# A change to a kernel

A Trainium2 kernel in Tile for eight cores. Each change is traced through the code before it is run; then its result is given, and at the end why.

## The inputs

From the reference program:

~~~python
D_MODEL = 1024
BATCH = 1
SEQ = 128
DEPTH = 1
DEC_BATCH = 1
DEC_SEQ = 512
PAST_LEN = 128
GRID_W = 64
N_DIFF_HEADS = 4
DIFF_HEAD_DIM = 64
ATT_WIDTH = N_DIFF_HEADS * 2 * DIFF_HEAD_DIM
N_FOURIER_GROUPS = 4
FOURIER_GROUP_DIM = 128
FOURIER_WIDTH = N_FOURIER_GROUPS * FOURIER_GROUP_DIM
MIX_WIDTH = ATT_WIDTH + FOURIER_WIDTH
IN_WIDTH = 3 * ATT_WIDTH + FOURIER_WIDTH
ROPE_BASE = 10000.0
Q_BLOCK = 128
N_PEER_HEADS = 8
PEER_KEY_DIM = 256
N_KEYS = 128
N_EXPERTS = N_KEYS * N_KEYS
PEER_TOPK = 16
TOKEN_BLOCK = 128
EPS = 1e-6
kernel_name = "hybrid_diffattn_fnet_peer_dit_step"
_drawn_inputs = setup_float32
def setup_float32(seed: int = 0) -> dict:
    key = jax.random.key(0)
    ks = jax.random.split(key, 24)
    f32 = jnp.float32
    nrm = lambda k, shp, sc: jax.random.normal(k, shp, f32) * sc
    D = D_MODEL
    cshape = (DEC_BATCH, DEPTH, PAST_LEN, N_DIFF_HEADS, 2 * DIFF_HEAD_DIM)
    return {
        "x_prompt": nrm(ks[0], (BATCH, SEQ, D), 1.0),
        "x_sample": nrm(ks[1], (DEC_BATCH, DEC_SEQ, D), 1.0),
        "cache_k": nrm(ks[2], cshape, 1.0),
        "cache_v": nrm(ks[3], cshape, 1.0),
        "c": nrm(ks[4], (DEC_BATCH, D), 1.0),
        "c_ctx": nrm(ks[5], (D,), 1.0),
        "w_mod": nrm(ks[6], (DEPTH, D, 6 * D), D ** -0.5),
        "b_mod": nrm(ks[7], (DEPTH, 6 * D), 0.01),
        "norm1_g": 1.0 + nrm(ks[8], (DEPTH, D), 0.05),
        "w_in": nrm(ks[9], (DEPTH, D, IN_WIDTH), D ** -0.5),
        "lam_q1": nrm(ks[10], (DEPTH, DIFF_HEAD_DIM), 0.1),
        "lam_k1": nrm(ks[11], (DEPTH, DIFF_HEAD_DIM), 0.1),
        "lam_q2": nrm(ks[12], (DEPTH, DIFF_HEAD_DIM), 0.1),
        "lam_k2": nrm(ks[13], (DEPTH, DIFF_HEAD_DIM), 0.1),
        "subln_g": 1.0 + nrm(ks[14], (DEPTH, 2 * DIFF_HEAD_DIM), 0.05),
        "w_fourier": nrm(ks[15], (DEPTH, N_FOURIER_GROUPS, FOURIER_GROUP_DIM, FOURIER_GROUP_DIM), FOURIER_GROUP_DIM ** -0.5),
        "w_out": nrm(ks[16], (DEPTH, MIX_WIDTH, D), MIX_WIDTH ** -0.5),
        "norm2_g": 1.0 + nrm(ks[17], (DEPTH, D), 0.05),
        "w_query": nrm(ks[18], (DEPTH, D, N_PEER_HEADS * PEER_KEY_DIM), D ** -0.5),
        "sub_keys": nrm(ks[19], (DEPTH, N_PEER_HEADS, 2, N_KEYS, PEER_KEY_DIM // 2), (PEER_KEY_DIM // 2) ** -0.5),
        "expert_u": nrm(ks[20], (DEPTH, N_EXPERTS, D), D ** -0.5),
        "expert_v": nrm(ks[21], (DEPTH, N_EXPERTS, D), 0.5),
        "final_g": 1.0 + nrm(ks[22], (D,), 0.05),
    }
def setup_float32(seed=0):
    import zlib
    import numpy as np
    out = dict(_drawn_inputs(seed))
    spreads = {}
    factors = {'lam_q1': 5.712}
    for name, (base, spread) in spreads.items():
        noise = np.random.default_rng([zlib.crc32(name.encode()), seed]).standard_normal(out[name].shape)
        drawn = base * np.exp(spread * noise) if base else spread * noise
        out[name] = __import__('jax').numpy.asarray(drawn.astype(out[name].dtype))
    for name, factor in factors.items():
        out[name] = (out[name] * factor).astype(out[name].dtype)
    return out
def setup_inputs():
    return {k: jnp.asarray(v).astype(jnp.bfloat16) for k, v in setup_float32(0).items()}
~~~

## The kernel

This version passes the check below. Parts that the changes do not touch are left out, as marked.

~~~python
import numpy as np
import concourse.bass as bass
from concourse import mybir
from concourse.kernels.custom_comms.mesh import tile_mesh_einops_device
BF = mybir.dt.bfloat16
F32 = mybir.dt.float32
I32 = mybir.dt.int32
U16 = mybir.dt.uint16
A = mybir.AluOpType
ACT = mybir.ActivationFunctionType
AX = mybir.AxisListType
ALL = [list(range(8))]
EPS = 1e-6
LAM_INIT = 0.2
# ... lines 15 to 29 left out
def _tables():
# ... lines 31 to 36 left out
    rope = np.stack([np.cos(ang).T, np.sin(ang).T], 0)
    rope = np.concatenate([rope, rope], axis=1)
# ... lines 39 to 49 left out
    t1 = np.arange(128)
# ... lines 51 to 56 left out
    pq = np.arange(64) // 4
    ones = np.ascontiguousarray((pq[:, None] == pq[None, :]).astype(np.float32) / 1024.0)
    return _bf(rope), _bf(const), _bf(dft), _bf(dfp), _bf(iota), ones
def kernel(tc, ins, outs):
# ... lines 61 to 63 left out
    d_const = nc.inline_tensor(const_np, name="c_const")
# ... lines 65 to 73 left out
    V, S, G, T, SP = nc.vector, nc.scalar, nc.gpsimd, nc.tensor, nc.sync
    ET = mybir.EngineType
    def act(out, in_, func, **k):
        return S.activation(out, in_, func, **k)
    def gate(dma, after):
        tc.add_manual_dep(dma.ins, after.ins.name, mybir.DependencyInfo(mybir.DependencyClass.Sync, mybir.DependencyReason.DATA), reason="order loads behind an exchange")
    import contextlib
    es = contextlib.ExitStack()
    with es:
        pers = es.enter_context(tc.sbuf_pool(name="pers", bufs=1))
        psA = es.enter_context(tc.psum_pool(name="psA", bufs=2))
        psB = es.enter_context(tc.psum_pool(name="psB", bufs=4))
        es.enter_context(tc.manual_schedule(engines={ET.PE, ET.Activation, ET.DVE, ET.SP}))
        def big(name):
            return psA.tile([128, 2, 512], F32, name=name, tag="big")
        def small(shape, dt, name):
            return psB.tile(shape, dt, name=name, tag="small")
        UT = pers.tile([128, 8, 2048], BF, name="UT", tag="ut")
        big32 = pers.tile([128, 16, 1024], BF, name="big32", tag="wq")
        WQ = big32[:].rearrange("p (d a) c -> p d (a c)", a=2)
        cst = pers.tile([128, 512], BF, name="cst")
        ident = cst[:, 0:128]
        rotm = cst[:, 128:256]
        cdm = cst[:, 256:384]
        nsd = cst[:, 384:512]
        skT = pers.tile([128, 16, 128], BF, name="skT")
        modall = pers.tile([128, 48, 2], F32, name="modall")
        vecT = pers.tile([128, 31], F32, name="vecT")
        g2c = pers.tile([64, 3, 256], BF, name="g2c")
        ones4 = pers.tile([64, 64], F32, name="ones4")
        x1 = pers.tile([80, 1024], F32, name="x1")
        nhalf = pers.tile([128, 1], F32, name="nhalf")
# ... lines 106 to 111 stand in the diff
            V.tensor_scalar(tmp, ss, 1.0 / n, EPS, op0=A.mult, op1=A.add)
            G.tensor_tensor(out, tmp, nhalf[0:out.shape[0], :], op=A.pow)
        with tc.sbuf_pool(name="front", bufs=1) as fr, tc.sbuf_pool(name="fr2", bufs=2) as fr2:
            f0cm = tc.sbuf_pool(name="f0", bufs=1)
            f0 = f0cm.__enter__()
# ... lines 117 to 123 stand in the diff
            xsm = xs[bass.ds(sh * 256, 256), :].rearrange("(a p) d -> p a d", p=128)
# ... lines 125 to 140 stand in the diff
            SP.dma_start(out=xt[:, 3, :], in_=xso[:, 1])
            wi = fr.tile([128, 8, 4, 128], BF, name="wi")
            wiv = ins["w_in"][0].rearrange("(a p) (f h c) -> p a f h c", p=128, f=4, h=4)
            wi_dma = []
            for f in (1, 0, 2, 3):
                wi_dma.append(SP.dma_start(out=wi[:, :, f, :], in_=wiv[:, :, f, bass.ds(hh, 1), :].rearrange("p a h c -> p a (h c)")))
            rp = fr.tile([128, 2, 512], BF, name="rp")
            rpv = d_rope[:, :, :].rearrange("k p t -> p k t")
            SP.dma_start(out=rp[:, :, 0:256], in_=rpv[:, :, bass.ds(sh * 256, 256)])
            SP.dma_start(out=rp[:, :, 256:512], in_=rpv[:, :, bass.ds(oh * 256, 256)])
            ck = fr.tile([128, 128], BF, name="ck")
            cv = fr.tile([128, 128], BF, name="cv")
            SP.dma_start(out=ck[:], in_=ins["cache_k"][0, 0, :, 0, :])
            SP.dma_start(out=cv[:], in_=ins["cache_v"][0, 0, :, 0, :])
            lq = f0.tile([128, 4, 64], BF, name="lq")
            for i, n in enumerate(("lam_q1", "lam_k1", "lam_q2", "lam_k2")):
                SP.dma_start(out=lq[:, i, :], in_=ins[n][0:1, :].partition_broadcast(128))
            wf = fr.tile([128, 128], BF, name="wf")
            SP.dma_start(out=wf[:], in_=ins["w_fourier"][0, 0])
            DT = fr.tile([128, 4, 2, 256], BF, name="DT")
            SP.dma_start(out=DT[:, 0:2], in_=d_dft[bass.ds(sh, 1), bass.ds(sh * 256, 256)].rearrange("o (a p) k t -> p (o a) (k t)", p=128))
            SP.dma_start(out=DT[:, 2:4], in_=d_dft[bass.ds(sh, 1), bass.ds(oh * 256, 256)].rearrange("o (a p) k t -> p (o a) (k t)", p=128))
# ... lines 163 to 168 left out
            for a in range(0, 8, 2):
                SP.dma_start(out=big32[:, a:a + 2, :], in_=uv[:, a:a + 2, :])
            for a in range(8):
                SP.dma_start(out=UN[8 + a], in_=uv[:, 8 + a, :])
            xo = fr.tile([80, 1024], BF, name="xo")
            skn = fr.tile([128, 16, 128], BF, name="skn")
            V.memset(nhalf[:], -0.5)
            G.iota(io4[:], pattern=[[0, 4], [1, 128]], base=0, channel_multiplier=0)
            th = f0.tile([128, 2, 8], F32, name="th")
            act(th[:], cc[:], ACT.Tanh, scale=0.5)
            V.tensor_scalar(th[:], th[:], 0.5, 0.5, op0=A.mult, op1=A.add)
            sf = f0.tile([128, 2, 8], F32, name="sf")
            V.tensor_tensor(sf[:], th[:], cc[:], op=A.mult)
            sc = f0.tile([128, 8, 4], BF, name="sc")
            scv = sc[:].rearrange("p j c -> p c j")
            V.tensor_copy(scv[:, 0:2], sf[:])
            V.tensor_tensor(scv[:, 2:4], sf[:], scv[:, 0:2], op=A.subtract)
            xT = fr.tile([128, 8, 768], BF, name="xT")
            ss = fr.tile([128, 5], F32, name="ss")
            rs = fr.tile([128, 5], F32, name="rs")
            rt = fr.tile([128, 5], F32, name="rt")
            cols = {0: (0, 128), 1: (128, 256), 2: (384, 512), 3: (512, 640), 4: (256, 384)}
# ... lines 191 to 200 stand in the diff
                for d in range(8):
                    T.transpose(pt[:, d, :], xn[:, d * 128:(d + 1) * 128], ident)
                XN[t] = pt
# ... lines 204 to 215 stand in the diff
            pm = small([128, 6, 4], F32, "pmod")
            for ct in range(6):
                for j in range(8):
                    T.matmul(pm[:, ct, :], wm[:, j, ct * 128:(ct + 1) * 128], sc[:, j, :], start=(j == 0), stop=(j == 7))
            modc = f0.tile([128, 12], F32, name="modc")
            mc3 = modc[:].rearrange("p (a c) -> p a c", c=2)
            V.tensor_tensor(mc3, pm[:, :, 0:2], vecT[:, 16:22].unsqueeze(2).broadcast_to([128, 6, 2]), op=A.add)
# ... lines 223 to 252 stand in the diff
            S.copy(kT[:, 0:128], pck[:])
            V.tensor_tensor(lj[:], lqv[:, :, 0, :], lqv[:, :, 1, :], op=A.mult)
            V.tensor_reduce(ld[:], lj[:], axis=AX.X, op=A.add)
            act(ld[:], ld[:], ACT.Exp)
            V.tensor_scalar(lam[:], ld[:, 0:1], ld[:, 1:2], LAM_INIT, op0=A.subtract, op1=A.add)
# ... lines 258 to 276 stand in the diff
            def vf(t):
                a, b = cols[t]
                lo = 256 if t < 4 else 128
                pvf = small([128, 512], F32, "pvf")
                for d in range(8):
                    T.matmul(pvf[:, lo:512], hT[:, d, a:b], wi3[:, d, lo:512], start=(d == 0), stop=(d == 7))
                S.copy(vfs[:, t, :], pvf[:, 256:512])
                if t == 4:
                    S.copy(kvp[:], pvf[0:64, 128:384])
            def utile(a, eng):
                pu = small([128, 8, 128], BF, "pu")
                for d in range(8):
                    T.transpose(pu[:, d, :], UN[a][:, d * 128:(d + 1) * 128], ident)
                (V.tensor_copy if eng == "v" else S.copy)(UT[:, :, a * 128:a * 128 + 128], pu[:])
            sb = fr.tile([128, 8, 2, 40], BF, name="sb")
            NQ = {0: 128, 1: 128, 2: 64}
# ... lines 293 to 295 left out
            MX, EE, ZZ, RR, PS, WT, PO, AN, SO, RO, TM = ({} for _ in range(11))
            for i in range(3):
                MX[i] = fr.tile([128, 2], F32, name=f"mx{i}")
# ... lines 299 to 301 left out
                RO[i] = fr.tile([128, 1], F32, name=f"ro{i}")
# ... lines 303 to 320 left out
            def sexp(i, m):
                p = PS[i, m, "v"]
                n = NQ[i]
                e = fr2.tile([128, 640], BF, name=f"e{m}")
                ev = e[0:n, 0:NK[i]]
                if len(p.shape) == 3:
                    ev = ev.rearrange("p (a b) -> p a b", a=2)
                act(ev, p, ACT.Exp, bias=MX[i][0:n, m:m + 1], accum_out=ZZ[i][0:n, m:m + 1])
                EE[i, m] = e
            def sw(i):
                n, k = NQ[i], NK[i]
                V.reciprocal(RR[i][0:n, :], ZZ[i][0:n, :])
                V.tensor_scalar(RR[i][0:n, 1:2], RR[i][0:n, 1:2], lam[0:n, :], None, op0=A.mult)
                e0, e1 = EE[i, 0][0:n, 0:k], EE[i, 1][0:n, 0:k]
                V.tensor_scalar(e1, e1, RR[i][0:n, 1:2], None, op0=A.mult)
                V.scalar_tensor_tensor(e1, e0, RR[i][0:n, 0:1], e1, op0=A.mult, op1=A.subtract)
            def sT(i):
                n, k = NQ[i], NK[i]
                nb = k // 128
                pw = small([128, 5, 128], BF, "pw")
                for b in range(nb):
                    T.transpose(pw[:, b, 0:n], EE[i, 1][0:n, b * 128:(b + 1) * 128], cst[0:n, 0:n])
                wT = fr2.tile([128, 5, 128], BF, name="wT")
                S.copy(wT[:, 0:nb, 0:n], pw[:, 0:nb, 0:n])
                WT[i] = wT
            def spv(i):
                n, nb = NQ[i], NK[i] // 128
                po = small([128, 128], F32, "po")
                for b in range(nb):
# ... lines 350 to 383 stand in the diff
            sexp(2, 1)
            vf(0)
            scores(0, 0)
            smax(0, 0)
# ... lines 388 to 409 stand in the diff
            T.matmul(pcd[:, 1, :], nsd, wf[:], start=True, stop=True)
            pf = small([128, 512], F32, "pf")
            for t in range(4):
                T.matmul(pf[:], vfs[:, t, 128:256], DT[:, t].rearrange("p a b -> p (a b)"), start=(t == 0), stop=(t == 3))
            spv(0)
            S.copy(cdw[:], pcd[:])
            sT(1)
            fc = fr.tile([128, 512], BF, name="fc")
            S.copy(fc[:], pf[:])
            pfp = small([128, 128], F32, "pfp")
# ... lines 420 to 425 stand in the diff
            T.matmul(pfo[:, 0:256], cdw[:, 1, :], fc[:, 256:512], start=False, stop=True)
            T.matmul(pfo[:, 256:320], cdw[:, 0, :], fcp[:, 0:64], start=True, stop=False)
            T.matmul(pfo[:, 256:320], cdw[:, 1, :], fcp[:, 64:128], start=False, stop=True)
            sout(2)
            sout(0)
# ... lines 431 to 436 stand in the diff
            f1 = f1cm.__enter__()
            wo = f1.tile([128, 8, 1024], BF, name="wo")
            wov = ins["w_out"][0].rearrange("(a p) c -> p a c", p=128)
            for a in range(0, 8, 2):
                SP.dma_start(out=wo[:, a:a + 2, :], in_=wov[:, a:a + 2, :])
            for s_ in range(2):
                for b in range(2):
                    SP.dma_start(out=xo[32 * s_ + 16 * b:32 * s_ + 16 * b + 16, :], in_=xs[bass.ds(pid * 16 + (256 * s_ + 128 * b), 16), :])
                SP.dma_start(out=xo[64 + 8 * s_:72 + 8 * s_, :], in_=xp[bass.ds(pid * 8 + 64 * s_, 8), :])
            skd = SP.dma_start(out=skn[:].rearrange("p a b -> p (a b)"), in_=ins["sub_keys"][0].rearrange("h p (a b) k -> (h p a) (b k)", b=16))
            gate(skd, sblast)
            SP.dma_start(out=ones4[:], in_=d_ones[:, :])
            wqv = ins["w_query"][0].rearrange("(a p) c -> p a c", p=128)
            for d in range(4, 8):
                SP.dma_start(out=WQ[:, d, :], in_=wqv[:, d, :])
            rv = f1.tile([128, 8, 2, 40], BF, name="rv")
            tile_mesh_einops_device(tc, rv[:].rearrange("p r k t -> p r (k t)"), sb[:].rearrange("p r k t -> p r (k t)"), rearrange="R p S f -> S p R f", replica_groups=ALL)
            g1row = f1.tile([80, 1024], BF, name="g1row")
            gex = f1.tile([128, 8, 80], BF, name="gex")
            gex2 = f1.tile([128, 2, 3, 16, 4], BF, name="gex2")
            A2 = f1.tile([128, 8, 2], F32, name="A2")
            A2e = f1.tile([128, 8, 80], F32, name="A2e")
            B2e = f1.tile([128, 8, 80], F32, name="B2e")
            G.tensor_scalar(A2[:], modall[:, 32:40, :], 1.0, None, op0=A.add)
            G.tensor_tensor(A2[:], A2[:], vecT[:, 8:16].unsqueeze(2).broadcast_to([128, 8, 2]), op=A.mult)
            def expand(dst, src):
                G.tensor_copy(dst[:, :, 0:64], src[:, :, 1:2].broadcast_to([128, 8, 64]))
                G.tensor_copy(dst[:, :, 64:80], src[:, :, 0:1].broadcast_to([128, 8, 16]))
            expand(gex[:], modall[:, 16:24, :])
            expand(A2e[:], A2[:])
            expand(B2e[:], modall[:, 24:32, :])
            for b in range(2):
# ... lines 469 to 481 stand in the diff
            mvp = mixT[:, :, 64:80].rearrange("p (k h) (s t) -> p k h s t", k=2, s=2)
            for k in range(2):
# ... lines 484 to 511 stand in the diff
            ph = small([128, 8, 80], BF, "ph")
            for d in range(8):
                T.transpose(ph[:, d, :], xh[:, d * 128:(d + 1) * 128], cst[0:80, 0:80])
            h2f = f1.tile([128, 8, 80], F32, name="h2f")
            V.tensor_tensor(h2f[:, 0:5], ph[:, 0:5], A2e[:, 0:5], op=A.mult)
            for d in range(5, 8):
                act(h2[:, d, 0:64], ph[:, d, 0:64], ACT.Identity, scale=A2[:, d, 1:2], bias=modall[:, 24 + d, 1:2])
                act(h2[:, d, 64:80], ph[:, d, 64:80], ACT.Identity, scale=A2[:, d, 0:1], bias=modall[:, 24 + d, 0:1])
            V.tensor_tensor(h2[:, 0:5], h2f[:, 0:5], B2e[:, 0:5], op=A.add)
# ... lines 521 to 537 stand in the diff
            pe = rcm.__enter__()
            rcm2 = tc.sbuf_pool(name="pe2", bufs=2, reuse_waits="tile")
            pe2 = rcm2.__enter__()
            VV = p0.tile([128, 16, 1024], BF, name="VV")
# ... lines 542 to 555 stand in the diff
                for k in lists:
                    V.max(dst[:, k, 0:8], src[:, k, :])
                for k in lists:
                    V.match_replace(wrk[:, k, :], dst[:, k, 0:8], src[:, k, :], low)
                for k in lists:
                    V.max(dst[:, k, 8:16], wrk[:, k, :])
            for g in range(4):
                pss = small([128, 512], F32, "pss")
                for i in range(4):
                    T.matmul(pss[0:80, i * 128:(i + 1) * 128], qTs[:, g * 4 + i, :], skT[:, g * 4 + i, :], start=True, stop=True)
                V.scalar_tensor_tensor(s_sb[:, g * 4:g * 4 + 4, :].rearrange("p a b -> p (a b)").bitcast(I32), pss[0:80, :].bitcast(I32), -128, io4[:], op0=A.bitwise_and, op1=A.bitwise_or)
                top2(v16, s_sb, s_sb, -3.0e38, range(4 * g, 4 * g + 4))
            ac = pers.tile([128, 16, 640], BF, name="ac", tag="wq")
            def u_step(e):
                pu2 = big("pu2")
                for hf in range(2):
# ... lines 572 to 578 stand in the diff
            fi = pe.tile([80, 8, 2, 16], F32, name="fi")
            V.tensor_copy(fi[:].rearrange("p a b c -> p (a b c)"), ii[:])
            V.tensor_scalar(fi[:, :, 0, :], fi[:, :, 0, :], 128.0, 128.0, op0=A.mult, op1=A.add)
            v4 = v16[:].rearrange("p (h b) r -> p h b r", b=2)
            cand = pe.tile([80, 8, 54], F32, name="cand")
            code = pe.tile([80, 8, 54], F32, name="code")
            for (i0, ni, nj, o) in ((0, 1, 16, 0), (1, 1, 8, 16), (2, 2, 5, 24), (4, 4, 3, 34), (8, 8, 1, 46)):
                for dst_, src in ((cand, v4), (code, fi[:])):
                    V.tensor_tensor(
                        dst_[:, :, o:o + ni * nj].rearrange("p h (i j) -> p h i j", j=nj),
                        src[:, :, 0, i0:i0 + ni].unsqueeze(3).broadcast_to([80, 8, ni, nj]),
                        src[:, :, 1, 0:nj].unsqueeze(2).broadcast_to([80, 8, ni, nj]), op=A.add)
# ... lines 591 to 595 left out
            V.tensor_tensor(mk[:], cand[:], t16[:, :, 15:16].broadcast_to([80, 8, 54]), op=A.is_ge)
            V.tensor_tensor(cand[:], cand[:], t16[:, :, 0:1].broadcast_to([80, 8, 54]), op=A.subtract)
            act(cand[:], cand[:], ACT.Exp)
            V.tensor_tensor(cand[:], cand[:], mk[:], op=A.mult)
            zz = pe.tile([80, 8], F32, name="zz")
            V.tensor_reduce(zz[:], cand[:], axis=AX.X, op=A.add)
            V.reciprocal(zz[:], zz[:])
            key = pe.tile([80, 8, 54, 2], U16, name="key")
            V.tensor_tensor(key[:].bitcast(BF)[:, :, :, 0], cand[:], zz[:].unsqueeze(2).broadcast_to([80, 8, 54]), op=A.mult)
            V.tensor_tensor(key[:, :, :, 1], code[:], mk[:], op=A.mult)
# ... lines 606 to 609 left out
            kk = k16[:].rearrange("p h k -> p (h k)")
            ex = pe.tile([80, 2, 128], I32, name="ex")
            V.tensor_scalar(ex[:, 0, :], kk.bitcast(I32), 23, None, op0=A.logical_shift_right)
            V.tensor_scalar(ex[:, 1, :], kk.bitcast(I32), 16, 127, op0=A.logical_shift_right, op1=A.bitwise_and)
            exb = pe.tile([80, 3, 128], BF, name="exb")
# ... lines 615 to 621 stand in the diff
                T.transpose(pe3[:, i, :], exb[:, i, :], cst[0:80, 0:80])
            eT = pe.tile([128, 3, 80], BF, name="eT")
            V.tensor_copy(eT[:], pe3[:])
            gr = {}
            CH = [4, 0, 1, 2, 3]
            XY = []
            def xy(j):
                X = pe2.tile([128, 128, 16], BF, name="X")
                Y = pe2.tile([128, 128, 16], BF, name="Y")
                sl = slice(16 * CH[j], 16 * CH[j] + 16)
                bc = lambda i: eT[:, i, sl].unsqueeze(1).broadcast_to([128, 128, 16])
                V.tensor_tensor(X[:], bc(0), iof[:], op=A.is_equal)
                V.tensor_tensor(X[:], X[:], bc(2), op=A.mult)
                V.tensor_tensor(Y[:], bc(1), iof[:], op=A.is_equal)
                XY.append((X, Y))
            def gmm(j):
                X, Y = XY[j]
                gs = pe2.tile([128, 8, 16, 16], BF, name="gs")
                for q in range(4):
                    pgt = small([128, 4, 128], F32, "pgt")
                    for i in range(4):
                        T.matmul(pgt[:, i, :], Y[:, :, 4 * q + i], X[:, :, 4 * q + i], start=True, stop=True)
                    S.copy(gs[:].rearrange("p s i t -> p (s i) t")[:, :, 4 * q:4 * q + 4], pgt[:].rearrange("p t i -> p i t"))
                g_ = p0.tile([128, 8, 16, 16], BF, name=f"gr{j}")
# ... lines 646 to 658 stand in the diff
            pe2 = vcm.__enter__()
            x1c = pers.tile([64, 5, 256], F32, name="x1c", tag="ut")
            SP.dma_start(out=x1c[:], in_=d_x1[:, :].rearrange("(j p) (q c) -> (p q) j c", j=5, q=4))
            acv = ac[:].rearrange("p e (r t) -> p e r t", r=8)
            aTs, reds, s3s = {}, {}, {}
            def mk_aT(j):
                aT = pe2.tile([128, 16, 8, 16], BF, name="aT")
                V.tensor_tensor(aT[:], acv[:, :, :, 16 * j:16 * j + 16], gr[j][:].rearrange("p r i t -> p i r t"), op=A.mult)
                aTs[j] = aT
            def fin_a(j):
                x2 = x1c[:, j, :]
                tmp = pe2.tile([64, 256], F32, name="tmp")
                V.tensor_tensor(tmp[:], reds[j][:], g2c[:, 1 if j < 4 else 0, :], op=A.mult)
                V.tensor_tensor(x2, tmp[:], x2, op=A.add)
                s3 = pe2.tile([64, 1], F32, name="s3")
                jk = pe2.tile([64, 256], BF, name="jk")
                act(jk[:], x2, ACT.Square, accum_out=s3[:])
                s3s[j] = s3
            def fin_b(j):
# ... lines 678 to 681 left out
                T.matmul(ps3[:], ones4[:], s3s[j][:], start=True, stop=True)
                V.tensor_scalar(m3[:], ps3[:], EPS, None, op0=A.add)
                G.tensor_tensor(r3[:], m3[:], nhalf[0:64, :], op=A.pow)
                yb = pe2.tile([64, 256], BF, name="yb")
                V.scalar_tensor_tensor(yb[:], x2, r3[:], g2c[:, 2, :], op0=A.mult, op1=A.mult)
                ya = pe2.tile([128, 1024], BF, name="ya")
                if j < 4:
                    tile_mesh_einops_device(tc, ya[:], yb[:], repeat="R (p q) c -> S (R p) (q c)", sizes={"q": 4}, replica_groups=ALL, stream="ag")
                    SP.dma_start(out=outs[1][0, 128 * j:128 * j + 128, :], in_=ya[:])
                else:
                    for s_ in range(2):
                        tile_mesh_einops_device(tc, ya[64 * s_:64 * s_ + 64, :], yb[32 * s_:32 * s_ + 32, :], repeat="R (p q) c -> S (R p) (q c)", sizes={"q": 4}, replica_groups=ALL, stream="ag")
                    SP.dma_start(out=outs[0][0], in_=ya[:])
            mk_aT(CH[0])
            mk_aT(CH[1])
            for n, j in enumerate(CH):
                pvv = big("pvv")
                part = pe2.tile([128, 1024], BF, name="part")
                def vmm(hf, e):
                    T.matmul(pvv[:, hf, :], aTs[j][:, e].rearrange("p r t -> p (r t)"), VV[:, e, hf * 512:hf * 512 + 512], start=(e == 0), stop=(e == 15))
                for e in range(16):
# ... lines 703 to 713 stand in the diff
                tile_mesh_einops_device(tc, red[:], part[:], reduce="R (S p) (q c) -> S (p q) c", sizes={"q": 4}, op=A.add, replica_groups=ALL, stream="rs")
                reds[j] = red
                if n + 2 < 5:
                    mk_aT(CH[n + 2])
            fin_a(CH[4])
            fin_b(CH[4])
            vcm.__exit__(None, None, None)
~~~

## The check

Each version is built for the chip and then run in the instruction-level simulator with its race detector on. The run must end, and the outputs must be finite and agree with the reference within bounds. A version can fail by a data race, a semaphore race, a deadlock, NaN or inf, wrong values, a read of memory that it has not written, or a refusal by the build. The simulator fills memory that was never written with NaN and refuses most reads of bytes that still belong to an earlier tile. Tile gives a tile its slot at its first write; tiles of one tag take their slots in the order in which the code first writes them, while other ready work may be reordered; a deadlock over slots is found when the kernel is built.

## Change 1, to the kernel above

~~~diff
--- before.py
+++ after.py
@@ -106,6 +106,7 @@
         lam = pers.tile([128, 1], F32, name="lam")
         iof = pers.tile([128, 128, 16], BF, name="iof")
         io4 = pers.tile([80, 512], I32, name="io4")
+        qTs = pers.tile([128, 16, 80], BF, name="qTs")
         h2 = pers.tile([128, 8, 80], BF, name="h2")
         h2a = pers.tile([128, 8, 8, 80], BF, name="h2a")
         def rstd(out, ss, n, tmp):
@@ -117,7 +118,17 @@
             cc = f0.tile([128, 2, 8], BF, name="cc")
             S.dma_start(out=cc[:, 0, :], in_=ins["c_ctx"][:].rearrange("(p j) -> p j", j=8))
             S.dma_start(out=cc[:, 1, :], in_=ins["c"][0].rearrange("(p j) -> p j", j=8))
+            S.dma_start(out=cst[:], in_=d_const[:, :])
             vec = f0.tile([31, 128], BF, name="vec")
+            G.dma_start(out=vec[16:22, :], in_=ins["b_mod"][0].rearrange("(a p) -> a p", p=128))
+            G.dma_start(out=vec[0:8, :], in_=ins["norm1_g"][0].rearrange("(a p) -> a p", p=128))
+            G.dma_start(out=vec[8:16, :], in_=ins["norm2_g"][0].rearrange("(a p) -> a p", p=128))
+            G.dma_start(out=vec[22:23, :], in_=ins["subln_g"][:, :])
+            G.dma_start(out=vec[23:31, :], in_=ins["final_g"][:].rearrange("(a p) -> a p", p=128))
+            wm = f0.tile([128, 8, 768], BF, name="wm")
+            wmv = ins["w_mod"][0].rearrange("(p j) c -> p j c", j=8)
+            for q in range(3):
+                SP.dma_start(out=wm[:, :, 256 * q:256 * q + 256], in_=wmv[:, :, 256 * q:256 * q + 256])
             xt = f0.tile([128, 5, 1024], BF, name="xt")
             xs = ins["x_sample"][0]
             xp = ins["x_prompt"][0]
@@ -125,16 +136,6 @@
             xso = xs[bass.ds(oh * 256, 256), :].rearrange("(a p) d -> p a d", p=128)
             SP.dma_start(out=xt[:, 0, :], in_=xsm[:, 0])
             SP.dma_start(out=xt[:, 1, :], in_=xsm[:, 1])
-            S.dma_start(out=cst[:], in_=d_const[:, :])
-            wm = f0.tile([128, 8, 768], BF, name="wm")
-            wmv = ins["w_mod"][0].rearrange("(p j) c -> p j c", j=8)
-            for q in range(3):
-                SP.dma_start(out=wm[:, :, 256 * q:256 * q + 256], in_=wmv[:, :, 256 * q:256 * q + 256])
-            S.dma_start(out=vec[16:22, :], in_=ins["b_mod"][0].rearrange("(a p) -> a p", p=128))
-            S.dma_start(out=vec[0:8, :], in_=ins["norm1_g"][0].rearrange("(a p) -> a p", p=128))
-            S.dma_start(out=vec[8:16, :], in_=ins["norm2_g"][0].rearrange("(a p) -> a p", p=128))
-            S.dma_start(out=vec[22:23, :], in_=ins["subln_g"][:, :])
-            S.dma_start(out=vec[23:31, :], in_=ins["final_g"][:].rearrange("(a p) -> a p", p=128))
             SP.dma_start(out=xt[0:64, 4, :], in_=xp[bass.ds(sh * 64, 64), :])
             SP.dma_start(out=xt[64:128, 4, :], in_=xp[bass.ds(oh * 64, 64), :])
             SP.dma_start(out=xt[:, 2, :], in_=xso[:, 0])
@@ -191,10 +192,14 @@
             order = (0, 1, 4, 2, 3)
             XN = {}
             def norm_a(t):
-                junk = f0.tile([128, 1024], BF, name="junk", bufs=1)
-                act(junk[:], xt[:, t, :], ACT.Square, accum_out=ss[:, t:t + 1])
+                junk = f0.tile([128, 1024], BF, name="junk", bufs=2)
+                if t == 1:
+                    V.scalar_tensor_tensor(junk[:], xt[:, t, :], 1.0, xt[:, t, :], op0=A.mult, op1=A.mult, accum_out=ss[:, t:t + 1])
+                else:
+                    act(junk[:], xt[:, t, :], ACT.Square, accum_out=ss[:, t:t + 1])
+            def norm_r(t):
+                rstd(rs[:, t:t + 1], ss[:, t:t + 1], 1024, rt[:, t:t + 1])
             def norm_b(t):
-                rstd(rs[:, t:t + 1], ss[:, t:t + 1], 1024, rt[:, t:t + 1])
                 xn = f0.tile([128, 1024], BF, name="xn", bufs=2)
                 V.tensor_scalar(xn[:], xt[:, t, :], rs[:, t:t + 1], None, op0=A.mult)
                 pt = small([128, 8, 128], BF, "pxt")
@@ -204,12 +209,6 @@
             def norm_c(t):
                 a, b = cols[t]
                 V.tensor_copy(xT[:, :, a:b], XN[t][:])
-            norm_a(0)
-            norm_a(1)
-            norm_b(0)
-            norm_b(1)
-            norm_c(0)
-            norm_c(1)
             pv_ = small([128, 31], BF, "pvec")
             T.transpose(pv_[:], vec[:], cst[0:31, 0:31])
             V.tensor_copy(vecT[:], pv_[:])
@@ -223,30 +222,47 @@
             mdone = V.tensor_tensor(mc3, pm[:, :, 2:4], mc3, op=A.add)
             tile_mesh_einops_device(tc, modall[:].rearrange("p (r a) c -> p r (a c)", r=8), modc[:], repeat="R p f -> S p R f", replica_groups=ALL)
             gate(wi_dma[1], mdone)
+            A1 = fr.tile([128, 8, 2], F32, name="A1")
+            hT = xT
+            def modulate(d, lo, hi, c, eng):
+                o = hT[:, d, lo:hi]
+                if eng is S:
+                    act(o, o, ACT.Identity, scale=A1[:, d, c:c + 1], bias=modall[:, d, c:c + 1])
+                else:
+                    eng.tensor_scalar(o, o, A1[:, d, c:c + 1], modall[:, d, c:c + 1], op0=A.mult, op1=A.add)
+            norm_a(0)
+            norm_a(1)
+            norm_r(0)
             norm_a(4)
+            norm_r(1)
+            norm_b(0)
+            norm_b(1)
             norm_a(2)
+            norm_r(4)
+            norm_c(0)
             norm_b(4)
+            norm_r(2)
+            norm_c(1)
             norm_a(3)
             norm_b(2)
             norm_c(4)
+            norm_r(3)
+            V.tensor_scalar(A1[:], modall[:, 8:16, :], 1.0, None, op0=A.add)
+            V.tensor_tensor(A1[:], A1[:], vecT[:, 0:8].unsqueeze(2).broadcast_to([128, 8, 2]), op=A.mult)
+            for d in range(4):
+                modulate(d, 0, 256, 1, S if d % 2 else V)
+                modulate(d, 256, 384, 0, G if d % 2 else V)
             norm_b(3)
             norm_c(2)
+            for d in range(4, 8):
+                modulate(d, 0, 256, 1, S if d % 2 else V)
+                modulate(d, 256, 384, 0, G if d % 2 else V)
             norm_c(3)
+            for d in range(8):
+                modulate(d, 384, 640, 1, S if d % 2 else V)
             lj = f0.tile([128, 2, 64], F32, name="lj")
             ld = f0.tile([128, 2], F32, name="ld")
             lqv = lq[:].rearrange("p (a b) e -> p a b e", b=2)
-            A1 = fr.tile([128, 8, 2], F32, name="A1")
-            V.tensor_scalar(A1[:], modall[:, 8:16, :], 1.0, None, op0=A.add)
-            V.tensor_tensor(A1[:], A1[:], vecT[:, 0:8].unsqueeze(2).broadcast_to([128, 8, 2]), op=A.mult)
-            hT = xT
-            for d in range(8):
-                sv = lambda t: t[:, d, :].rearrange("p (s t) -> p s t", s=2)[:, :, 0:256]
-                pvw = lambda t: t[:, d, 256:384]
-                if d % 2 == 0:
-                    V.tensor_scalar(sv(hT), sv(xT), A1[:, d, 1:2], modall[:, d, 1:2], op0=A.mult, op1=A.add)
-                else:
-                    act(sv(hT), sv(xT), ACT.Identity, scale=A1[:, d, 1:2], bias=modall[:, d, 1:2])
-                (G if d % 2 else V).tensor_scalar(pvw(hT), pvw(xT), A1[:, d, 0:1], modall[:, d, 0:1], op0=A.mult, op1=A.add)
             kT = fr.tile([128, 768], BF, name="kT")
             pck = small([128, 128], BF, "pck")
             T.transpose(pck[:], ck[:], ident)
@@ -258,19 +274,14 @@
             pk = big("pk")
             pq = small([128, 320], F32, "pq")
             for d in range(8):
-                st, sp = d == 0, d == 7
-                T.matmul(pk[:, 0, 0:384], wi[:, d, 1, :], hT[:, d, 0:384], start=st, stop=sp)
-                T.matmul(pk[:, 1, 0:256], wi[:, d, 1, :], hT[:, d, 384:640], start=st, stop=sp)
+                T.matmul(pk[:, 0, 0:384], wi[:, d, 1, :], hT[:, d, 0:384], start=(d == 0), stop=(d == 7))
             for d in range(8):
                 T.matmul(pq[:], wi[:, d, 0, :], hT[:, d, 0:320], start=(d == 0), stop=(d == 7))
-            kTv = kT[:].rearrange("p (g t) -> p g t", g=2)
+            for d in range(8):
+                T.matmul(pk[:, 1, 0:256], wi[:, d, 1, :], hT[:, d, 384:640], start=(d == 0), stop=(d == 7))
             kraw = fr.tile([128, 2, 256], BF, name="kraw")
             qT = fr.tile([128, 320], BF, name="qT")
             qraw = fr.tile([128, 256], BF, name="qraw")
-            S.copy(kraw[:], pk[:, :, 0:256])
-            V.tensor_copy(kT[:, 384:512], pk[:, 0, 256:384])
-            act(qraw[:], pq[:, 0:256], ACT.Copy, scale=0.125)
-            V.tensor_scalar(qT[:, 256:320], pq[:, 256:320], 0.125, None, op0=A.mult)
             vfs = fr.tile([128, 5, 256], BF, name="vfs")
             kvp = fr.tile([64, 256], BF, name="kvp")
             wi3 = wi[:].rearrange("p a f c -> p a (f c)")
@@ -350,34 +361,37 @@
                     T.matmul(po[0:n, :], WT[i][:, b, 0:n], VB[i][b], start=(b == 0), stop=(b == nb - 1))
                 an = fr2.tile([128, 128], BF, name="an")
                 act(an[0:n, :], po[0:n, :], ACT.Square, accum_out=SO[i][0:n, :])
+                AN[i] = an
+                PO[i] = po
+            def snorm(i):
+                n = NQ[i]
                 rstd(RO[i][0:n, :], SO[i][0:n, :], 128, TM[i][0:n, :])
-                V.tensor_scalar(an[0:n, :], po[0:n, :], RO[i][0:n, :], 1.0 - LAM_INIT, op0=A.mult, op1=A.mult)
-                AN[i] = an
+                V.tensor_scalar(AN[i][0:n, :], PO[i][0:n, :], RO[i][0:n, :], 1.0 - LAM_INIT, op0=A.mult, op1=A.mult)
             def sout(i):
                 n = NQ[i]
                 pa = small([128, 128], BF, "pa")
                 T.transpose(pa[:, 0:n], AN[i][0:n, :], cst[0:n, 0:n])
                 o = sb[:, :, 0, 16 * i:16 * i + 16] if i < 2 else sb[:, :, 0, 32:40]
                 return V.tensor_scalar(o, pa[:, 0:n].rearrange("p (r i) -> p r i", r=8), vecT[:, 22:23], None, op0=A.mult)
-            prk = small([128, 2, 256], F32, "prk")
-            T.matmul(prk[:].rearrange("p a b -> p (a b)"), rotm, kraw[:].rearrange("p a b -> p (a b)"), start=True, stop=True)
+            def rope(dst, raw, cs, tag):
+                pr = small([128, 256], F32, "prr")
+                T.matmul(pr[:], rotm, raw, start=True, stop=True)
+                ta = fr.tile([128, 256], BF, name=f"ta{tag}")
+                tb = fr.tile([128, 256], BF, name=f"tb{tag}")
+                V.tensor_tensor(ta[:], raw, rp[:, 0, cs], op=A.mult)
+                V.tensor_tensor(tb[:], pr[:], rp[:, 1, cs], op=A.mult)
+                V.tensor_tensor(dst, ta[:], tb[:], op=A.add)
+            S.copy(kraw[:, 0, :], pk[:, 0, 0:256])
+            V.tensor_copy(kT[:, 384:512], pk[:, 0, 256:384])
+            act(qraw[:], pq[:, 0:256], ACT.Copy, scale=0.125)
+            V.tensor_scalar(qT[:, 256:320], pq[:, 256:320], 0.125, None, op0=A.mult)
+            S.copy(kraw[:, 1, :], pk[:, 1, 0:256])
             vf(4)
-            prq = small([128, 256], F32, "prq")
-            T.matmul(prq[:], rotm, qraw[:], start=True, stop=True)
+            rope(qT[:, 0:256], qraw[:], slice(0, 256), 0)
+            rope(kT[:, 128:384], kraw[:, 0, :], slice(0, 256), 1)
             scores(2, 0)
             scores(2, 1)
-            rpc = rp[:, 0, :].rearrange("p (g t) -> p g t", g=2)
-            rps = rp[:, 1, :].rearrange("p (g t) -> p g t", g=2)
-            t1 = fr.tile([128, 2, 256], BF, name="t1")
-            t2 = fr.tile([128, 2, 256], BF, name="t2")
-            t3 = fr.tile([128, 256], BF, name="t3")
-            t4 = fr.tile([128, 256], BF, name="t4")
-            V.tensor_tensor(t1[:], kraw[:], rpc, op=A.mult)
-            V.tensor_tensor(t2[:], prk[:], rps, op=A.mult)
-            V.tensor_tensor(kTv[:, :, 128:384], t1[:], t2[:], op=A.add)
-            V.tensor_tensor(t3[:], qraw[:], rp[:, 0, 0:256], op=A.mult)
-            V.tensor_tensor(t4[:], prq[:], rp[:, 1, 0:256], op=A.mult)
-            V.tensor_tensor(qT[:, 0:256], t3[:], t4[:], op=A.add)
+            rope(kT[:, 512:768], kraw[:, 1, :], slice(256, 512), 2)
             smax(2, 0)
             smax(2, 1)
             sexp(2, 0)
@@ -388,22 +402,23 @@
             sexp(0, 0)
             scores(0, 1)
             smax(0, 1)
+            sexp(0, 1)
             sw(2)
-            sexp(0, 1)
             vf(1)
             scores(1, 0)
             smax(1, 0)
             sexp(1, 0)
-            sw(0)
             sT(2)
             scores(1, 1)
             smax(1, 1)
+            sw(0)
             sexp(1, 1)
             vf(2)
+            spv(2)
+            vf(3)
             sT(0)
-            vf(3)
-            spv(2)
             sw(1)
+            snorm(2)
             cdw = fr.tile([128, 2, 128], BF, name="cdw")
             pcd = small([128, 2, 128], F32, "pcd")
             T.matmul(pcd[:, 0, :], cdm, wf[:], start=True, stop=True)
@@ -420,6 +435,8 @@
             T.matmul(pfp[:], vfs[:, 4, 128:256], DP[:].rearrange("p a b -> p (a b)"), start=True, stop=True)
             fcp = fr.tile([128, 128], BF, name="fcp")
             S.copy(fcp[:], pfp[:])
+            snorm(0)
+            utile(0, "s")
             spv(1)
             pfo = small([128, 320], F32, "pfo")
             T.matmul(pfo[:, 0:256], cdw[:, 0, :], fc[:, 0:256], start=True, stop=False)
@@ -431,6 +448,7 @@
             for b in range(2):
                 V.tensor_copy(sb[:, :, 1, 16 * b:16 * b + 16], pfo[:, 128 * b:128 * b + 128].rearrange("p (r i) -> p r i", r=8))
             V.tensor_copy(sb[:, :, 1, 32:40], pfo[:, 256:320].rearrange("p (r i) -> p r i", r=8))
+            snorm(1)
             sblast = sout(1)
             f0cm.__exit__(None, None, None)
             f1cm = tc.sbuf_pool(name="f1", bufs=1, reuse_waits="tile")
@@ -469,13 +487,18 @@
                 for c in range(3):
                     src = modall[:, 40:48, c] if c < 2 else vecT[:, 23:31]
                     G.tensor_copy(gex2[:, b, c], src.rearrange("p (q b) -> p b q", b=2)[:, b].unsqueeze(1).broadcast_to([128, 16, 4]))
-            for a in range(8):
+            for a in range(2, 8):
                 utile(a, "vs"[a % 2])
             for hf in range(2):
                 pg = small([128, 512], F32, "pg")
                 for d in range(4):
                     T.matmul(pg[0:80, d * 128:(d + 1) * 128], gex[:, hf * 4 + d, :], ident, start=True, stop=True)
                 S.copy(g1row[:, hf * 512:hf * 512 + 512], pg[0:80, :])
+            pg2 = big("pg2")
+            for b in range(2):
+                for c in range(3):
+                    T.matmul(pg2[0:64, b, c * 128:(c + 1) * 128], gex2[:, b, c].rearrange("p a q -> p (a q)"), ident, start=True, stop=True)
+            S.copy(g2c[:].rearrange("p c (b k) -> p b c k", b=2), pg2[0:64, :, 0:384].rearrange("p b (c k) -> p b c k", c=3))
             mixT = f1.tile([128, 8, 80], BF, name="mixT")
             rvv = rv[:].rearrange("p (h s) k t -> p h s k t", s=2)
             mvs = mixT[:, :, 0:64].rearrange("p (k h) (s t) -> p k h s t", k=2, s=2)
@@ -484,28 +507,30 @@
                 mcopy = V.tensor_copy(mvs[:, k], rvv[:, :, :, k, 0:32])
                 V.tensor_copy(mvp[:, k], rvv[:, :, :, k, 32:40])
             po1 = big("po1")
-            ss2 = f1.tile([80, 2], F32, name="ss2")
+            ss2 = f1.tile([80, 3], F32, name="ss2")
             rs2 = f1.tile([80, 1], F32, name="rs2")
             tm2 = f1.tile([80, 1], F32, name="tm2")
             jk2 = f1.tile([80, 512], BF, name="jk2")
-            for hf in range(2):
-                cs = slice(512 * hf, 512 * hf + 512)
+            for k, (lo, hi) in enumerate(((0, 512), (512, 768), (768, 1024))):
+                po = po1[0:80, lo // 512, lo % 512:lo % 512 + hi - lo]
                 for kt in range(8):
-                    T.matmul(po1[0:80, hf, :], mixT[:, kt, :], wo[:, kt, cs], start=(kt == 0), stop=(kt == 7))
-                V.tensor_tensor(x1[:, cs], po1[0:80, hf, :], g1row[:, cs], op=A.mult)
-                V.tensor_tensor(x1[:, cs], x1[:, cs], xo[:, cs], op=A.add)
-                act(jk2[:], x1[:, cs], ACT.Square, accum_out=ss2[:, hf:hf + 1])
-            for g in range(2):
+                    T.matmul(po, mixT[:, kt, :], wo[:, kt, lo:hi], start=(kt == 0), stop=(kt == 7))
+                V.tensor_tensor(x1[:, lo:hi], po, g1row[:, lo:hi], op=A.mult)
+                V.tensor_tensor(x1[:, lo:hi], x1[:, lo:hi], xo[:, lo:hi], op=A.add)
+                act(jk2[:, 0:hi - lo], x1[:, lo:hi], ACT.Square, accum_out=ss2[:, k:k + 1])
+            def psk_(g, eng):
                 psk = small([128, 8, 128], BF, "psk")
                 for i in range(8):
                     T.transpose(psk[:, i, :], skn[:, g * 8 + i, :], ident)
-                S.copy(skT[:].rearrange("p h (a b) -> p b h a", b=16)[:, 8 * g:8 * g + 8], psk[:].rearrange("p b (h a) -> p b h a", a=8))
-            for a in range(8, 10):
-                utile(a, "s")
+                (V.tensor_copy if eng == "v" else S.copy)(skT[:].rearrange("p h (a b) -> p b h a", b=16)[:, 8 * g:8 * g + 8], psk[:].rearrange("p b (h a) -> p b h a", a=8))
+            utile(8, "s")
+            utile(9, "s")
+            psk_(0, "s")
             for d in range(4):
                 SP.dma_start(out=WQ[:, d, :], in_=wqv[:, d, :])
             SP.dma_start(out=iof[:].rearrange("p a b -> p (a b)"), in_=d_iota[:, :].partition_broadcast(128))
             V.tensor_tensor(ss2[:, 0:1], ss2[:, 0:1], ss2[:, 1:2], op=A.add)
+            V.tensor_tensor(ss2[:, 0:1], ss2[:, 0:1], ss2[:, 2:3], op=A.add)
             rstd(rs2[:], ss2[:, 0:1], 1024, tm2[:])
             xh = f1.tile([80, 1024], BF, name="xh")
             V.tensor_scalar(xh[:], x1[:], rs2[:], None, op0=A.mult)
@@ -521,17 +546,21 @@
             tile_mesh_einops_device(tc, h2a[:].rearrange("p r d t -> p r (d t)"), h2[:].rearrange("p d t -> p (d t)"), repeat="R p f -> S p R f", replica_groups=ALL)
             kva = f1.tile([64, 8, 256], BF, name="kva")
             tile_mesh_einops_device(tc, kva[:], kvp[:], repeat="R p f -> S p R f", replica_groups=ALL)
-            for a in range(10, 16):
-                utile(a, "vs"[a % 2])
+            psk_(1, "v")
+            for g in range(4):
+                pq2 = small([128, 4, 80], F32, "pq2")
+                for i in range(4):
+                    hp = g * 4 + i
+                    for d in range(8):
+                        T.matmul(pq2[:, i, :], WQ[:, d, hp * 128:(hp + 1) * 128], h2[:, d, :], start=(d == 0), stop=(d == 7))
+                S.copy(qTs[:, g * 4:g * 4 + 4, :], pq2[:])
+                utile(10 + g, "vs"[g % 2])
+            utile(14, "v")
+            utile(15, "s")
             for i in range(2):
                 for s in range(2):
                     SP.dma_start(out=outs[2 + i][0, 0, s * 64:s * 64 + 64, :, :], in_=kva[:].rearrange("p (h s) f -> p h s f", s=2)[:, :, s, i * 128:(i + 1) * 128])
             SP.dma_start(out=d_x1[:, :], in_=x1[:])
-            pg2 = big("pg2")
-            for b in range(2):
-                for c in range(3):
-                    T.matmul(pg2[0:64, b, c * 128:(c + 1) * 128], gex2[:, b, c].rearrange("p a q -> p (a q)"), ident, start=True, stop=True)
-            S.copy(g2c[:].rearrange("p c (b k) -> p b c k", b=2), pg2[0:64, :, 0:384].rearrange("p b (c k) -> p b c k", c=3))
             f1cm.__exit__(None, None, None)
         with tc.sbuf_pool(name="pe0", bufs=1, reuse_waits="tile") as p0:
             rcm = tc.sbuf_pool(name="pe1", bufs=1, reuse_waits="tile")
@@ -542,14 +571,6 @@
             vv = ins["expert_v"][0].rearrange("(a p) d -> p a d", p=128)
             for g in range(0, 16, 2):
                 SP.dma_start(out=VV[:, g:g + 2, :], in_=vv[:, g:g + 2, :])
-            qTs = pe.tile([128, 16, 80], BF, name="qTs")
-            for g in range(4):
-                pq2 = small([128, 4, 80], F32, "pq2")
-                for i in range(4):
-                    hp = g * 4 + i
-                    for d in range(8):
-                        T.matmul(pq2[:, i, :], WQ[:, d, hp * 128:(hp + 1) * 128], h2[:, d, :], start=(d == 0), stop=(d == 7))
-                S.copy(qTs[:, g * 4:g * 4 + 4, :], pq2[:])
             s_sb = pe.tile([80, 16, 128], F32, name="s_sb")
             v16 = pe.tile([80, 16, 16], F32, name="v16")
             def top2(dst, src, wrk, low, lists):
@@ -572,7 +593,7 @@
                     for d in range(8):
                         T.matmul(pu2[:, hf, 0:320], UT[:, d, e * 128:(e + 1) * 128], h2a[:, hf * 4:hf * 4 + 4, d, :], start=(d == 0), stop=(d == 7))
                 act(ac[:, e, :].rearrange("p (a b) -> p a b", a=2), pu2[:, :, 0:320], ACT.Gelu)
-            for e in range(8):
+            for e in range(5):
                 u_step(e)
             ii = pe.tile([80, 256], I32, name="ii")
             V.tensor_scalar(ii[:], v16[:].rearrange("p a b -> p (a b)").bitcast(I32), 127, None, op0=A.bitwise_and)
@@ -615,7 +636,7 @@
             V.tensor_scalar(exb[:, 0, :], ex[:, 0, :], -1.0, None, op0=A.add)
             V.tensor_copy(exb[:, 1, :], ex[:, 1, :])
             V.tensor_copy(exb[:, 2, :], kk.bitcast(BF).rearrange("p (k b) -> p k b", b=2)[:, :, 0])
-            for e in range(8, 10):
+            for e in range(5, 10):
                 u_step(e)
             pe3 = small([128, 3, 80], BF, "pe3")
             for i in range(3):
@@ -646,13 +667,11 @@
                 tile_mesh_einops_device(tc, g_[:].rearrange("p r i t -> p r (i t)"), gs[:].rearrange("p s i t -> p s (i t)"), rearrange="R p S f -> S p R f", replica_groups=ALL)
                 gr[CH[j]] = g_
             u_step(10)
-            u_step(11)
             for j in range(5):
                 xy(j)
-            for j in range(4):
+            for j in range(5):
+                u_step(11 + j)
                 gmm(j)
-                u_step(12 + j)
-            gmm(4)
             rcm2.__exit__(None, None, None)
             rcm.__exit__(None, None, None)
             vcm = tc.sbuf_pool(name="pv", bufs=2, reuse_waits="tile")
@@ -703,11 +722,11 @@
                     vmm(0, e)
                 if n:
                     fin_a(CH[n - 1])
+                S.copy(part[:, 0:512], pvv[:, 0, :])
                 for e in range(16):
                     vmm(1, e)
-                    if n and e == 3:
+                    if n and e == 9:
                         fin_b(CH[n - 1])
-                S.copy(part[:, 0:512], pvv[:, 0, :])
                 S.copy(part[:, 512:768], pvv[:, 1, 0:256])
                 V.tensor_copy(part[:, 768:1024], pvv[:, 1, 256:512])
                 red = pe2.tile([64, 256], BF, name="red")
~~~

### Trace

1. Hunks in order, without judgement.
- 106: `qTs` moves to `pers` ([128,16,80] BF, 2560 B per partition).
- 117/125: `cst` loads earlier, `vec` loads move to `G.dma_start`, and the `wm` loads go ahead of `xt`.
- 191/204/223: `junk` gets bufs=2, `norm_r` is split off, t=1 is squared on V, the norms come after the modulation matmuls, and `modulate` works in place on column ranges of `hT = xT`.
- 258/350: the `pk` bank 1 matmuls come after `pq`, `snorm` is split from `spv`, and a `rope` helper uses [128,256] `prr` tiles (tag "small").
- 388/420/431: attention steps are reordered, and `utile(0, "s")` and the `snorm` calls are added.
- 469: `range(8)` becomes `range(2, 8)` for `utile`, and `pg2` moves up.
- 484/521: the output projection runs in three column groups, `ss2` has three columns, `psk_` is a helper, and the `pq2` matmuls are interleaved with `utile(10 + g)`.
- 542 to 703: the old `pq2` block goes, the `u_step` calls are redistributed, and the `part` copy moves up.

2. Loads. `vec` rows 16:22, 0:8, 8:16, 22:23 and 23:31 cover 0..30, so the transpose of `vec[:]` reads written rows. The copies are BF to BF, legal from the Pool queue. `gate(wi_dma[1], mdone)` stalls SP at the second `wi` load. What `mdone` needs (`wm`, `vec`, `cc`, `cst`) is loaded before that or on other queues, so no cycle arises.

3. Front "small" slots, four in rotation: pvec 0, pmod 1, pxt of t=0 in 2, t=1 in 3, t=4 in 0, t=2 in 1, t=3 in 2, pck 3, pq 0. Does t=3 wait on something later? It needs `norm_c(0)`, which stands before `norm_b(3)`. pck needs `norm_c(1)`, also earlier, and pq needs `norm_c(4)`, earlier. `xn` has two slots, and the third tile waits only for the transposes of t=0. Closed.

4. Modulation ranges. `cols` puts t=0,1 in 0:256, t=4 in 256:384 and t=2,3 in 384:640. `modulate(d, 0, 256, ...)` follows `norm_c(0)` and `norm_c(1)`, the 256:384 call follows `norm_c(4)`, and the 384:640 loop follows `norm_c(3)`. Each column is scaled once. The Pool operands are `hT`, `A1` and `modall`, all SBUF. `A1` waits on the exchange of `modc`, whose producer precedes it on V. For the V square, `scalar_tensor_tensor(..., accum_out=...)`, the Trainium skill does not state the accumulator's reduction; nothing printed contradicts a sum.

5. `pk`: bank 0 finishes, then `pq` in another bank, then bank 1 with its own `start`. Each group is alone in its bank while open. `kraw[:, 0]` and `kraw[:, 1]` are copied before the `rope` calls that read them. `kT` is covered: 0:128 from `pck`, 128:384 by `rope`, 384:512 by the V copy, 512:768 by `rope`.

6. Attention rings. Is a slot awaited whose last reader stands behind the waiter? `e0`: the tile of `sexp(1, 0)` needs `sw(2)`, which is earlier. `e1`: `sexp(1, 1)` needs `sT(2)`, earlier. `wT`: `sT(1)` needs `spv(2)`, earlier. `an`: `spv(1)` writes the third tile on ScalarE, while its first tile is read by `sout(2)`, later in the code on PE. PE reaches that transpose after the `pfo` matmuls, which need `cdw`, `fc` and `fcp`, all copied on ScalarE before `spv(1)`. `AN[2]` comes from `snorm(2)`, earlier. PE therefore proceeds without the waiting ScalarE instruction; no cycle.

7. "small" there: `pf` comes four tiles after the `po` of `spv(2)`, and `snorm(2)` reads that earlier. The order then is spv(0), sT(1), pfp, utile(0), spv(1), pfo, sout(2), sout(0), sout(1). `spv(1)` waits at most for the `po` of `spv(0)`, freed by `snorm(0)` just before. `sout(1)` waits at most for the `po` of `spv(1)`, freed by `snorm(1)` just before. Closed. The `scores` body is left out.

8. `utile` coverage. One call writes `UT[:, :, a * 128:a * 128 + 128]`. Which a are called? The old code had `range(8)`, `range(8, 10)` and `range(10, 16)`, 0..15 in full. The new calls are `utile(0, "s")`, `for a in range(2, 8)`, `utile(8, "s")`, `utile(9, "s")`, `utile(10 + g, ...)` for g=0..3 giving 10..13, `utile(14, "v")` and `utile(15, "s")`. That is 0, 2..7, 8, 9, 10..15: fifteen calls, with a=1 absent.

9. Could a=1 be called elsewhere? The hunk headers agree: the hunk at 420 is 6 to 8 lines, exactly `snorm(0)` and `utile(0, "s")`, and the next offset of +17 matches 431 to 448. The printed lines between hunks hold no `utile` call. Left-out lines are unchanged, and the passing version already covered a=1 in its own `range(8)`, so nothing points to a second call there. No other printed instruction writes `UT`; the loads go into `big32` and `UN`.

10. Who reads those bytes? `u_step(e)` runs `T.matmul(pu2[:, hf, 0:320], UT[:, d, e * 128:(e + 1) * 128], ...)`. At e=0 it reads columns 0:128, written. At e=1 it reads 128:256 for d=0..7 as the stationary operand. The next tile with tag "ut", `x1c`, comes much later. So these bytes of `UT`, the first tile of `pers`, hold no written data when read. The loops `range(5)`, `range(5, 10)`, 10 and `11 + j` cover 0..15, so e=1 is certain on every schedule. The operand is the simulator's NaN fill, which would carry through Gelu into `ac[:, 1]`.

11. Does something fail earlier? `WQ[:, 0:4]` overwrites `big32` rows 0..7 behind the utile readers; losing one reader only shortens that wait. The three column groups of `po1` use bank 0, then bank 1 at 0:256, then bank 1 at 256:512; the groups run one after another, and finished data survives the second `start`, which by the Trainium skill's PSUM page clears bits and not data. Tile orders V's read against PE's write in the same bank. `ss2` columns 0, 1 and 2 are all written before they are summed.

12. Space while `f1` is open, largest items in bytes: `pers` about 97284 with `qTs`; `fr` about 63100 if `UN[8..15]` lie there; `fr2` 8192; `f1` about 37900. The sum is near 206500 against the roughly 212992 that the Trainium skill's SBUF page leaves. The growth is 2560 B plus 4 B of `ss2`; the extra `junk` lies in `f0`, about 32300, below `f1`. It appears to fit, though some left-out tiles cannot be counted.

13. The tail. `pq2` needs `WQ` and `h2`, both before it; `ac` takes the "wq" slot after those reads. `xy(2)` waits for `gmm(0)`, which needs PE and ScalarE and not later V work. The earlier `part` copy reads `pvv` bank 0 after its stop. No fault there.

14. Ranking: the absent a=1 transpose is certain, whereas no cycle, race or illegal operand was found before it. The forecast is that the run reaches `u_step(1)` and reads `UT[:, :, 128:256]`, which was never written; NaN downstream is the consequence.

Verdict before the run: it reads memory that it has not written, or goes out of bounds (chance of passing: 3 in 100).

### Result

The version read memory that it had not written, or went out of bounds.

~~~text
concourse.bass_interp.WorkerFailure: Worker process crashed during simulation: 1 (exit code 1), 2 (exit code 1), 3 (exit code 1), 4 (exit code 1), 5 (exit code 1), 6 (exit code 1), 7 (exit code 1)
Worker 1 raised RuntimeError: Attempt to read data for sbuf tensor UT_107 (id: 6) accessed memory that's uninitialized
(The other workers' errors are in this exception's `raised`, and on stderr.)
~~~

## Trying a fix

Step 8 of the trace found this fault, and step 10 its reader: the uninitialized bytes of `UT_107` are columns 128:256 of `UT`, lost when `range(8)` became `range(2, 8)` with only `utile(0, "s")` moved out. The loop has to start at 1.

~~~diff
--- before.py
+++ after.py
@@ -488,5 +488,5 @@
                     src = modall[:, 40:48, c] if c < 2 else vecT[:, 23:31]
                     G.tensor_copy(gex2[:, b, c], src.rearrange("p (q b) -> p b q", b=2)[:, b].unsqueeze(1).broadcast_to([128, 16, 4]))
-            for a in range(2, 8):
+            for a in range(1, 8):
                 utile(a, "vs"[a % 2])
             for hf in range(2):
~~~

The sixteen blocks of `UT` are then each written once, before any `u_step`. The added tile takes one more turn of the "small" ring, among tiles that free themselves by their own copy, and its source rows are overwritten only by the later `WQ` loads. No byte of SBUF is added. The remaining risk is a race or wrong values that the early stop hid, for instance in the reordered front; the trace's walk of those parts makes that unlikely. Chance of passing: 88 in 100.

The patched version passed the check.

The check passed, so the missing block was the fault that stopped this run. The patch cures it and gives up nothing: `utile(0, "s")` stays in the attention part. That the source of block 1 lies in `big32`, under the later `WQ` loads, rests on left-out lines. No run tested the reordered hunks alone, and the patched version was not run on a chip.

## Why change 1 failed

The deciding rule is that every byte a matmul reads must first be written; it comes from the check's statement. Before the change one loop, `for a in range(8)`, ran through all the low blocks, so no index could fall between two places. By the code, a chip would go wrong too (not run): the matmuls of `u_step(1)` would use whatever bytes lay there, and the result goes into `ac[:, 1]`.

The trace in hindsight. Steps 8 and 10 decided it and hold.

Step 14 is false in "NaN downstream is the consequence": the simulator refused the read, so no NaN went downstream in this run. Step 10's remark that the NaN fill would carry into `ac[:, 1]` did not come about either.

Recounted, the 97284 bytes of `pers` and the order of the "small" tiles agree with the code. Step 9 rests partly on left-out lines. The message names only the tensor `UT_107`, not the columns; that block 1 was the only one missing is borne out by the pass once that block is written. Step 12 could not count the left-out tiles, and step 7 did not see the `scores` body. The pass of the patched version closes the doubts on space, deadlock and the V accumulator for the simulator.

To carry over. When a change moves some iterations of a tile-filling loop to another place, list every index the new calls cover and compare the list with the indices the readers use, since one skipped index leaves a slice unwritten.
